# Placement of the fold-map set-up in the Vector engine's side schedule for the second block's modulation vectors

A Trainium2 kernel in raw Bass, reviewed for correctness before it was run.

## The reference

~~~python
import math
import jax, jax.numpy as jnp
from jax import lax
import numpy as np
D_MODEL = 2048
BATCH = 1
SEQ = 256
DEPTH = 1
N_BRANCHES = 3
POOL_WINDOWS = (2, 4, 8, 16)
N_POOL_GROUPS = 4
POOL_DIM = D_MODEL // 2
POOL_GROUP_DIM = POOL_DIM // N_POOL_GROUPS
CONV_DIM = D_MODEL // 2
CONV_WIDTH = 3
N_HEADS = 8
HEAD_DIM = 128
N_KV_HEADS = 2
GROUP = N_HEADS // N_KV_HEADS
ATTN_DIM = N_HEADS * HEAD_DIM
IDX_HEADS = 16
IDX_DIM = 64
TOPK_MAX = 256
Q_BLOCK = 128
NUM_BUCKETS = 32
MAX_EXACT = NUM_BUCKETS // 2
MAX_DISTANCE = 128
BRANCH_DIM = D_MODEL // 2
MLP_HIDDEN = 4 * D_MODEL
NORM_EPS = 1e-6
IN_SPLITS = (POOL_DIM, CONV_DIM, CONV_DIM, CONV_DIM, ATTN_DIM, N_KV_HEADS * HEAD_DIM,
             N_KV_HEADS * HEAD_DIM, IDX_HEADS * IDX_DIM, IDX_DIM, IDX_HEADS)
IN_WIDTH = sum(IN_SPLITS)
def _split_points():
    pts, acc = [], 0
    for w in IN_SPLITS[:-1]:
        acc += w
        pts.append(acc)
    return pts
def rmsnorm(x, g):
    xf = x.astype(jnp.float32)
    y = xf * lax.rsqrt(jnp.mean(jnp.square(xf), axis=-1, keepdims=True) + NORM_EPS)
    return (y * g.astype(jnp.float32)).astype(x.dtype)
def t5_bucket(dist):
    n = jnp.maximum(dist, 0)
    nf = jnp.maximum(n, 1).astype(jnp.float32)
    large = MAX_EXACT + (jnp.log(nf / MAX_EXACT) / math.log(MAX_DISTANCE / MAX_EXACT)
                         * (NUM_BUCKETS - MAX_EXACT)).astype(jnp.int32)
    large = jnp.minimum(large, NUM_BUCKETS - 1)
    return jnp.where(n < MAX_EXACT, n, large)
def pool_mixer(u, pool_w, pool_scale):
    B, S, _ = u.shape
    ug = u.astype(jnp.float32).reshape(B, S, N_POOL_GROUPS, POOL_GROUP_DIM)
    c0 = jnp.concatenate([jnp.zeros((B, 1, N_POOL_GROUPS, POOL_GROUP_DIM), jnp.float32),
                          jnp.cumsum(ug, axis=1)], axis=1)
    t = jnp.arange(S)
    win = jnp.array(POOL_WINDOWS, jnp.int32)
    lo = jnp.maximum(t[:, None] + 1 - win[None, :], 0)
    g_ar = jnp.arange(N_POOL_GROUPS)[None, :]
    window_sum = c0[:, 1:] - c0[:, lo, g_ar]
    cnt = (t[:, None] + 1 - lo).astype(jnp.float32)[None, :, :, None]
    d = window_sum / cnt - ug
    y = jnp.einsum('bsgc,gcd->bsgd', d, pool_w.astype(jnp.float32))
    return (y.reshape(B, S, POOL_DIM) * pool_scale.astype(jnp.float32)).astype(u.dtype)
def conv_mixer(u, gate_c, gate_b, conv_w):
    z = gate_c * u
    y = lax.conv_general_dilated(z, conv_w[:, None, :], window_strides=(1,),
                                 padding=[(CONV_WIDTH - 1, 0)],
                                 dimension_numbers=('NWC', 'WIO', 'NWC'),
                                 feature_group_count=CONV_DIM)
    return gate_b * y
def sparse_attention(q, k, v, q_idx, k_idx, w_idx, rel_bias):
    B, S = q.shape[0], q.shape[1]
    topk = min(TOPK_MAX, S // 4)
    nblk = S // Q_BLOCK
    key_pos = jnp.arange(S)
    k_idx32 = k_idx.astype(jnp.float32)
    table = rel_bias.astype(jnp.float32)
    def to_blocks(a):
        return jnp.moveaxis(a.reshape((B, nblk, Q_BLOCK) + a.shape[2:]), 1, 0)
    def block_fn(args):
        qb, qib, wb, blk = args
        q_pos = blk * Q_BLOCK + jnp.arange(Q_BLOCK)
        dots = jnp.einsum('bthd,bsd->bths', qib.astype(jnp.float32), k_idx32)
        score = jnp.einsum('bth,bths->bts', wb.astype(jnp.float32) * IDX_HEADS ** -0.5,
                           jax.nn.relu(dots))
        causal = key_pos[None, :] <= q_pos[:, None]
        score = jnp.where(causal[None], score, -jnp.inf)
        _, idx = lax.top_k(score, topk)
        k_sel = jax.vmap(lambda kb, ib: kb[ib])(k, idx)
        v_sel = jax.vmap(lambda vb, ib: vb[ib])(v, idx)
        qg = qb.reshape(B, Q_BLOCK, N_KV_HEADS, GROUP, HEAD_DIM).astype(jnp.float32)
        logits = jnp.einsum('btgrd,btkgd->btgrk', qg, k_sel.astype(jnp.float32)) * HEAD_DIM ** -0.5
        dist = q_pos[None, :, None] - idx
        bias = table[t5_bucket(dist)]
        bias = bias.reshape(B, Q_BLOCK, topk, N_KV_HEADS, GROUP).transpose(0, 1, 3, 4, 2)
        logits = jnp.where((dist >= 0)[:, :, None, None, :], logits + bias, -jnp.inf)
        p = jax.nn.softmax(logits, axis=-1)
        o = jnp.einsum('btgrk,btkgd->btgrd', p, v_sel.astype(jnp.float32))
        return o.reshape(B, Q_BLOCK, ATTN_DIM).astype(q.dtype)
    out = lax.map(block_fn, (to_blocks(q), to_blocks(q_idx), to_blocks(w_idx),
                             jnp.arange(nblk, dtype=jnp.int32)))
    return jnp.moveaxis(out, 0, 1).reshape(B, S, ATTN_DIM)
def first_inputs(seed: int = 0) -> dict:
    key = jax.random.key(seed)
    ks = jax.random.split(key, 13)
    def nrm(k, shape, scale):
        return jax.random.normal(k, shape, jnp.float32) * scale
    return {
        'x': nrm(ks[0], (BATCH, SEQ, D_MODEL), 1.0),
        'norm_gains': 1.0 + nrm(ks[1], (DEPTH, 4, D_MODEL), 0.05),
        'w_in': nrm(ks[2], (DEPTH, D_MODEL, IN_WIDTH), D_MODEL ** -0.5),
        'pool_w': nrm(ks[3], (DEPTH, N_POOL_GROUPS, POOL_GROUP_DIM, POOL_GROUP_DIM), POOL_GROUP_DIM ** -0.5),
        'pool_scale': 1.0 + nrm(ks[4], (DEPTH, POOL_DIM), 0.05),
        'conv_w': nrm(ks[5], (DEPTH, CONV_WIDTH, CONV_DIM), CONV_WIDTH ** -0.5),
        'rel_bias': nrm(ks[6], (NUM_BUCKETS, N_HEADS), 0.5),
        'w_branch': nrm(ks[7], (DEPTH, N_BRANCHES, BRANCH_DIM, D_MODEL), BRANCH_DIM ** -0.5),
        'w_gate': nrm(ks[8], (DEPTH, D_MODEL, N_BRANCHES * D_MODEL), D_MODEL ** -0.5),
        'b_gate': nrm(ks[9], (DEPTH, N_BRANCHES, D_MODEL), 0.1),
        'w_out': nrm(ks[10], (DEPTH, D_MODEL, D_MODEL), D_MODEL ** -0.5),
        'w_up': nrm(ks[11], (DEPTH, D_MODEL, MLP_HIDDEN), D_MODEL ** -0.5),
        'w_down': nrm(ks[12], (DEPTH, MLP_HIDDEN, D_MODEL), MLP_HIDDEN ** -0.5),
    }
def first_block(x, norm_gains, w_in, pool_w, pool_scale, conv_w, rel_bias, w_branch,
              w_gate, b_gate, w_out, w_up, w_down):
    B, S, D = x.shape
    pts = _split_points()
    for l in range(DEPTH):
        g = norm_gains[l]
        h = rmsnorm(x, g[0])
        proj = h @ w_in[l]
        (u_pool, u_conv, c_gate, b_gate_conv, q, k, v, qi, ki, wi) = jnp.split(proj, pts, axis=-1)
        y_pool = pool_mixer(u_pool, pool_w[l], pool_scale[l])
        y_conv = conv_mixer(u_conv, c_gate, b_gate_conv, conv_w[l])
        y_attn = sparse_attention(q.reshape(B, S, N_HEADS, HEAD_DIM),
                                  k.reshape(B, S, N_KV_HEADS, HEAD_DIM),
                                  v.reshape(B, S, N_KV_HEADS, HEAD_DIM),
                                  qi.reshape(B, S, IDX_HEADS, IDX_DIM), ki, wi, rel_bias)
        branches = jnp.stack([y_pool, y_conv, y_attn], axis=2)
        up = jnp.einsum('bsnc,ncd->bsnd', branches, w_branch[l])
        gates = jax.nn.sigmoid((h @ w_gate[l]).reshape(B, S, N_BRANCHES, D) + b_gate[l])
        mixed = jnp.sum(gates * up, axis=2) @ w_out[l]
        x = x + rmsnorm(mixed, g[1])
        h = rmsnorm(x, g[2])
        m = jnp.square(jax.nn.relu(h @ w_up[l])) @ w_down[l]
        x = x + rmsnorm(m, g[3])
    return x
CTX_LEN = 256
GRID_W = 64
ATT_W = (3 * D_MODEL) // 4
N_Q_HEADS = ATT_W // HEAD_DIM
N_KV_HEADS_2 = 4
Q_PER_KV = N_Q_HEADS // N_KV_HEADS_2
KV_W = N_KV_HEADS_2 * HEAD_DIM
FNET_W = D_MODEL // 4
N_FNET_GROUPS = 4
FNET_GROUP = FNET_W // N_FNET_GROUPS
ROPE_THETA = 10000.0
ROPE_AXIS_DIM = HEAD_DIM // 2
ROPE_NFREQ = ROPE_AXIS_DIM // 2
EPS = 1e-6
OFF_Q = 0
OFF_K = OFF_Q + ATT_W
OFF_V = OFF_K + KV_W
OFF_ZA = OFF_V + KV_W
OFF_UB = OFF_ZA + ATT_W
OFF_ZB = OFF_UB + FNET_W
OFF_GA = OFF_ZB + FNET_W
OFF_GB = OFF_GA + D_MODEL
IN_W = OFF_GB + D_MODEL
R_ZA = 0
R_UB = OFF_UB - OFF_ZA
R_ZB = OFF_ZB - OFF_ZA
R_GA = OFF_GA - OFF_ZA
R_GB = OFF_GB - OFF_ZA
def _rmsnorm(x, g):
    xf = x.astype(jnp.float32)
    y = xf * lax.rsqrt(jnp.mean(xf * xf, axis=-1, keepdims=True) + EPS)
    return (y * g.astype(jnp.float32)).astype(x.dtype)
def _modulate(h, shift, scale):
    return h * (1 + scale) + shift
def _heads(p, lo, n_heads):
    b, n, _ = p.shape
    return p[..., lo:lo + n_heads * HEAD_DIM].reshape(b, n, n_heads, HEAD_DIM)
def _axial_rope_tables(n_tokens):
    rows = n_tokens // GRID_W
    row_pos = jnp.repeat(jnp.arange(rows, dtype=jnp.float32), GRID_W)
    col_pos = jnp.tile(jnp.arange(GRID_W, dtype=jnp.float32), rows)
    inv = ROPE_THETA ** (-jnp.arange(ROPE_NFREQ, dtype=jnp.float32) / ROPE_NFREQ)
    ang = jnp.stack([row_pos[:, None] * inv, col_pos[:, None] * inv], axis=1)
    return jnp.cos(ang), jnp.sin(ang)
def _rope(x, cos, sin):
    b, n, h, _ = x.shape
    xf = x.astype(jnp.float32).reshape(b, n, h, 2, 2, ROPE_NFREQ)
    x1, x2 = xf[..., 0, :], xf[..., 1, :]
    cc, ss = cos[None, :, None], sin[None, :, None]
    out = jnp.stack([x1 * cc - x2 * ss, x2 * cc + x1 * ss], axis=-2)
    return out.reshape(b, n, h, HEAD_DIM).astype(x.dtype)
def _attention(q, k, v):
    b, n = q.shape[:2]
    nblk = n // Q_BLOCK
    qb = q.reshape(b, nblk, Q_BLOCK, N_KV_HEADS_2, Q_PER_KV, HEAD_DIM).transpose(1, 0, 2, 3, 4, 5)
    def block(qi):
        s = jnp.einsum('bqhgd,bkhd->bhgqk', qi, k, preferred_element_type=jnp.float32)
        w = jax.nn.softmax(s, axis=-1).astype(v.dtype)
        return jnp.einsum('bhgqk,bkhd->bqhgd', w, v)
    o = lax.map(block, qb)
    return o.transpose(1, 0, 2, 3, 4, 5).reshape(b, n, ATT_W)
def _fourier_mix(u):
    b, n, _ = u.shape
    ug = u.astype(jnp.float32).reshape(b, n, N_FNET_GROUPS, FNET_GROUP)
    y = jnp.fft.fftn(ug, axes=(1, 3), norm="ortho").real
    return y.reshape(b, n, FNET_W).astype(u.dtype)
def _merge(p_rest, attn, w_pa, w_pb, w_o):
    z_a = p_rest[..., R_ZA:R_UB]
    u_b = p_rest[..., R_UB:R_ZB]
    z_b = p_rest[..., R_ZB:R_GA]
    g_a = jax.nn.sigmoid(p_rest[..., R_GA:R_GB])
    g_b = jax.nn.sigmoid(p_rest[..., R_GB:])
    y_a = (attn * jax.nn.silu(z_a)) @ w_pa
    y_b = (_fourier_mix(u_b) * jax.nn.silu(z_b)) @ w_pb
    return (g_a * y_a + g_b * y_b) @ w_o
def second_inputs(seed: int = 0) -> dict:
    key = jax.random.key(seed)
    ks = jax.random.split(key, 16)
    f32 = jnp.float32
    nrm = lambda k, shape, s: jax.random.normal(k, shape, f32) * s
    return {
        "x": nrm(ks[0], (BATCH, SEQ, D_MODEL), 1.0),
        "c": nrm(ks[1], (BATCH, D_MODEL), 1.0),
        "ctx": nrm(ks[2], (BATCH, CTX_LEN, D_MODEL), 1.0),
        "c_ctx": nrm(ks[3], (D_MODEL,), 1.0),
        "w_ada": nrm(ks[4], (DEPTH, D_MODEL, 3 * D_MODEL), D_MODEL ** -0.5),
        "b_ada": nrm(ks[5], (DEPTH, 3 * D_MODEL), 0.01),
        "norm_g": 1.0 + nrm(ks[6], (DEPTH, D_MODEL), 0.01),
        "w_in": nrm(ks[7], (DEPTH, D_MODEL, IN_W), D_MODEL ** -0.5),
        "q_norm_g": 1.0 + nrm(ks[8], (DEPTH, HEAD_DIM), 0.01),
        "k_norm_g": 1.0 + nrm(ks[9], (DEPTH, HEAD_DIM), 0.01),
        "w_proj_a": nrm(ks[10], (DEPTH, ATT_W, D_MODEL), ATT_W ** -0.5),
        "w_proj_b": nrm(ks[11], (DEPTH, FNET_W, D_MODEL), FNET_W ** -0.5),
        "w_out": nrm(ks[12], (DEPTH, D_MODEL, D_MODEL), D_MODEL ** -0.5),
        "final_g": 1.0 + nrm(ks[13], (D_MODEL,), 0.01),
    }
def second_block(x, c, ctx, c_ctx, w_ada, b_ada, norm_g, w_in, q_norm_g, k_norm_g,
              w_proj_a, w_proj_b, w_out, final_g):
    n_lat = x.shape[1]
    cos, sin = _axial_rope_tables(n_lat)
    q_scale = HEAD_DIM ** -0.5
    silu_c = jax.nn.silu(c)
    silu_cc = jax.nn.silu(c_ctx)
    xs, cs = x, ctx
    for l in range(DEPTH):
        last = l == DEPTH - 1
        w_l = w_in[l]
        shift, scale, gate = jnp.split(silu_c @ w_ada[l] + b_ada[l], 3, axis=-1)
        shift_c, scale_c, gate_c = jnp.split(silu_cc @ w_ada[l] + b_ada[l], 3, axis=-1)
        h = _modulate(_rmsnorm(xs, norm_g[l]), shift[:, None], scale[:, None])
        hc = _modulate(_rmsnorm(cs, norm_g[l]), shift_c, scale_c)
        pc_kv = hc @ w_l[:, OFF_K:OFF_ZA]
        kc = _rmsnorm(_heads(pc_kv, 0, N_KV_HEADS_2), k_norm_g[l])
        vc = _heads(pc_kv, KV_W, N_KV_HEADS_2)
        p = h @ w_l
        q = _rope(_rmsnorm(_heads(p, OFF_Q, N_Q_HEADS), q_norm_g[l]), cos, sin) * q_scale
        k = _rope(_rmsnorm(_heads(p, OFF_K, N_KV_HEADS_2), k_norm_g[l]), cos, sin)
        v = _heads(p, OFF_V, N_KV_HEADS_2)
        attn = _attention(q, jnp.concatenate([k, kc], axis=1), jnp.concatenate([v, vc], axis=1))
        y = _merge(p[..., OFF_ZA:], attn, w_proj_a[l], w_proj_b[l], w_out[l])
        new_xs = xs + gate[:, None] * y
        if not last:
            qc = _rmsnorm(_heads(hc @ w_l[:, OFF_Q:OFF_K], 0, N_Q_HEADS), q_norm_g[l]) * q_scale
            attn_c = _attention(qc, kc, vc)
            yc = _merge(hc @ w_l[:, OFF_ZA:], attn_c, w_proj_a[l], w_proj_b[l], w_out[l])
            cs = cs + gate_c * yc
        xs = new_xs
    return _rmsnorm(xs, final_g)
def setup_inputs(seed=0):
    out = dict(first_inputs(seed))
    for name, value in second_inputs(seed + 1).items():
        if name != "x":
            out[name + "_2"] = value
    return out
def reference(
    x, norm_gains, w_in, pool_w, pool_scale, conv_w, rel_bias, w_branch, w_gate, b_gate, w_out,
    w_up, w_down, c_2, ctx_2, c_ctx_2, w_ada_2, b_ada_2, norm_g_2, w_in_2, q_norm_g_2,
    k_norm_g_2, w_proj_a_2, w_proj_b_2, w_out_2, final_g_2,
):
    x = first_block(
        x, norm_gains, w_in, pool_w, pool_scale, conv_w, rel_bias, w_branch, w_gate, b_gate,
        w_out, w_up, w_down,
    )
    return second_block(
        x, c_2, ctx_2, c_ctx_2, w_ada_2, b_ada_2, norm_g_2, w_in_2, q_norm_g_2, k_norm_g_2,
        w_proj_a_2, w_proj_b_2, w_out_2, final_g_2,
    )
_drawn_inputs = setup_inputs
def setup_inputs(seed=0):
    import zlib
    import numpy as np
    out = dict(_drawn_inputs(seed))
    spreads = {}
    factors = {'ctx_2': 5.758,
     'b_ada_2': 8.0,
     'norm_g_2': 8.0,
     'q_norm_g_2': 8.0,
     'k_norm_g_2': 8.0,
     'final_g_2': 5.563}
    for name, (base, spread) in spreads.items():
        noise = np.random.default_rng([zlib.crc32(name.encode()), seed]).standard_normal(out[name].shape)
        drawn = base * np.exp(spread * noise) if base else spread * noise
        out[name] = __import__('jax').numpy.asarray(drawn.astype(out[name].dtype))
    for name, factor in factors.items():
        out[name] = (out[name] * factor).astype(out[name].dtype)
    return out
~~~

## The kernel before

This version failed with a data race:

~~~text
RaceCondition: Single-core race (core 0)
WRITE(quart_118) without proper synchronization with prior op WRITE(oneh_116) that updates s_oneh to 16, but this WRITE only waited on s_oneh >= 0. The prior op is SDMA packets on SWDGE queue 0 (qPoolDynamic) engines 0,1,2,3,4,5,6,7,8,9,10,11,12,13,14,15 (#0 on engine 0).
Prior Instruction I-1938 :  PL DMACopy wait:S[s_raw0]>=16 out=[dt.float32@oneh_116_set:[[384, 32], [1, 384]]] in=[dt.float32@in_k_onehot_set:[[384, 32], [1, 384]]] queue=qPoolDynamic mode=Copy oob_is_err=True cce_op=AluOpType.bypass single_packet=False ant_dge_precooked=False  update:S[s_oneh]+=16
Current Instruction I-22554 : DVE TensorReduce out=[dt.float32@quart_118_set:[[256, 128], [1, 32]]] in=[dt.float32@ident_80_set:[[128, 128], [1, 32], [32, 4]]] op=AluOpType.add axis=AxisListType.X  update:S[s_dve_step]++1
~~~

Parts that the change does not touch are left out, as marked.

~~~python
import math
from collections import defaultdict
from contextlib import ExitStack
import numpy as np
import concourse.bass as bass
from concourse import mybir
from concourse.alu_op_type import AluOpType as ALU
ACT = mybir.ActivationFunctionType
AX = mybir.AxisListType.X
F32 = mybir.dt.float32
F32R = mybir.dt.float32r
D = 2048
EPS = 1e-6
KC = 2
NRAW = 5
NSPL = 4
AHEAD = 3
ATT_SCALE = 128 ** -0.5
BIG = 1e30
SKEW = 128 * 513 + 384
def constants():
    t = np.arange(256)
    onehot = np.zeros((32, 384), np.float32)
    for j in range(384):
        d = 255 - j
        if d >= 0:
            b = d if d < 16 else min(16 + int(math.log(d / 16) / math.log(8) * 16), 31)
            onehot[b, j] = 1.0
    cm = np.where(t[None, :] <= t[:, None], 0.0, -BIG)
    cm = cm.reshape(2, 128, 256).transpose(1, 0, 2).reshape(128, 512)
    inv = np.float32(10000.0) ** (-np.arange(32, dtype=np.float32) / np.float32(32))
    ang = np.stack([(t // 64).astype(np.float32)[:, None] * inv, (t % 64).astype(np.float32)[:, None] * inv], 1)
    co, si = np.cos(ang.astype(np.float64)), np.sin(ang.astype(np.float64))
    rc = np.tile(np.stack([co, co], 2).reshape(256, 128), (1, 4))
    rs = np.tile(np.stack([-si, si], 2).reshape(256, 128), (1, 4))
    rc = rc.reshape(2, 128, 512).transpose(1, 0, 2).reshape(128, 1024)
    rs = rs.reshape(2, 128, 512).transpose(1, 0, 2).reshape(128, 1024)
    a = 2 * np.pi * (np.outer(t, t[:128]) % 256) / 256
    cs = np.concatenate([np.cos(a), np.sin(a)], 1).reshape(128, 2 * 256)
    d = np.arange(128)
    b = 2 * np.pi * (np.outer(d, d) % 128) / 128
    cd = np.concatenate([np.cos(b), -np.sin(b)], 1) / math.sqrt(256 * 128)
    f = {"k_ident": np.eye(128), "k_recip": np.tile(1.0 / np.arange(1, 17), (128, 1)), "k_onehot": onehot, "k_cm": cm, "k_rc": rc, "k_rs": rs,
         "k_cs": cs, "k_cd": cd}
    return {n: np.ascontiguousarray(v, dtype=np.float32) for n, v in f.items()}
RELEASES = {"copy": 2, "kk": 2, "vw": 2, "pool": 2, "cu": 2, "cc": 2, "cb": 2, "gate": 4, "br": 2, "wo": 2, "up": 2, "dn": 2,
            "qk": 2, "v": 2, "silu": 2, "gate2": 4, "pb": 2, "pa": 2, "o2": 2}
class Job:
    def __init__(self, name, mode, x, w, cols, ep, arg=None, nkt=16, kt0=0, wk0=0, fresh=False):
        self.name, self.mode, self.x, self.cols, self.ep, self.arg = name, mode, x, cols, ep, arg
        self.nkt, self.kt0, self.fresh = nkt, kt0, fresh
        self.w = w.rearrange("(k p) n -> p k n", p=128)[:, wk0:wk0 + nkt, :]
        self.n = sum(c[1] for c in cols)
class Steps:
    def __init__(self, sem):
        self.sem, self.n = sem, 0
    def up(self):
        self.n += 1
        return 1
def job_list(a):
    w_in, w_in2 = a["w_in"][0], a["w_in_2"][0]
    wbr, wg = a["w_branch"][0], a["w_gate"][0]
    def blk(c0):
        return [(c0, 512)]
    jobs = [Job("qi0", "W", "x0", w_in, blk(5632), "copy", fresh=True),
            Job("qi1", "W", "x0", w_in, blk(6144), "copy"),
            Job("kk", "W", "x0", w_in, [(5120, 256), (6656, 64), (6656, 64)], "kk"),
            Job("vw", "T", "x0", w_in, [(5376, 256), (6720, 16)], "vw"),
            Job("pool0", "W", "x0", w_in, blk(0), "pool", 0),
            Job("pool1", "W", "x0", w_in, blk(512), "pool", 1)]
    for b in range(2):
        jobs += [Job(f"cu{b}", "W", "x0", w_in, blk(1024 + 512 * b), "cu", b),
                 Job(f"cc{b}", "W", "x0", w_in, blk(2048 + 512 * b), "cc", b),
                 Job(f"cb{b}", "W", "x0", w_in, blk(3072 + 512 * b), "cb", b)]
    jobs += [Job("q0", "W", "x0", w_in, blk(4096), "copy"), Job("q1", "W", "x0", w_in, blk(4608), "copy")]
    for n, x, k0 in ((0, "pool", 0), (1, "conv", 8), (2, "ya", 0)):
        for c in range(4):
            jobs += [Job(f"g{n}{c}", "W", "x0", wg, blk(2048 * n + 512 * c), "gate", (n, c)),
                     Job(f"b{n}{c}", "W", x, wbr[n], blk(512 * c), "br", (n, c), nkt=8, kt0=k0, fresh=c == 0)]
    jobs += [Job(f"wo{c}", "T", "mix", a["w_out"][0], blk(512 * c), "wo", c, fresh=c == 0) for c in range(4)]
    jobs += [Job("kc", "T", "ctx", w_in2, blk(1536), "qk", ("kc", 0), fresh=True)]
    for b in range(4):
        jobs += [Job(f"up{b}{c}", "W", "x1", a["w_up"][0], blk(2048 * b + 512 * c), "up", (b, c), fresh=b + c == 0) for c in range(4)]
        jobs += [Job(f"dn{b}{c}", "T", f"hid{b}", a["w_down"][0], blk(512 * c), "dn", (b, c), wk0=16 * b, fresh=c == 0) for c in range(4)]
    jobs += [Job("vc", "T", "ctx", w_in2, blk(2048), "v", "vc"),
             Job("k", "T", "x2", w_in2, blk(1536), "qk", ("k", 0), fresh=True),
             Job("vx", "T", "x2", w_in2, blk(2048), "v", "vx"),
             Job("qq0", "T", "x2", w_in2, blk(0), "qk", ("q", 0)),
             Job("za0", "W", "x2", w_in2, blk(2560), "silu", 0),
             Job("qq1", "T", "x2", w_in2, blk(512), "qk", ("q", 1)),
             Job("za1", "W", "x2", w_in2, blk(3072), "silu", 4),
             Job("ub", "T", "x2", w_in2, blk(4096), "v", "ub"),
             Job("zb", "W", "x2", w_in2, blk(4608), "silu", 12),
             Job("qq2", "T", "x2", w_in2, blk(1024), "qk", ("q", 2)),
             Job("za2", "W", "x2", w_in2, blk(3584), "silu", 8)]
    def g2(c):
        return [Job(f"ga{c}", "W", "x2", w_in2, blk(5120 + 512 * c), "gate2", ("a", c)),
                Job(f"gb{c}", "W", "x2", w_in2, blk(7168 + 512 * c), "gate2", ("b", c)),
                Job(f"pb{c}", "W", "four", a["w_proj_b_2"][0], blk(512 * c), "pb", c, nkt=4, kt0=12, fresh=c == 0)]
    def pa(c):
        return [Job(f"pa{c}", "W", "att", a["w_proj_a_2"][0], blk(512 * c), "pa", c, nkt=12, fresh=c == 0)]
    jobs += g2(0) + g2(1) + pa(0) + pa(1) + g2(2) + pa(2) + g2(3) + pa(3)
    jobs += [Job(f"o2{c}", "T", "mg", a["w_out_2"][0], blk(512 * c), "o2", c, fresh=c == 0) for c in range(4)]
    return jobs
def program(nc, a, out, scratch_e, scratch_x):
    ctx = ExitStack()
    with ctx:
        ctx.enter_context(nc.allow_low_precision("float32 values are kept in two exact float32r parts"))
        jobs = job_list(a)
        chunks, of, given = [], {}, [0, 0]
        for i, j in enumerate(jobs):
            of[j.name] = j
            j.pair, j.first = i % 2, len(chunks)
            chunks += [(j, k) for k in range(0, j.nkt, KC)]
            j.end = len(chunks)
            j.before = given[j.pair]
            given[j.pair] += RELEASES[j.ep]
            j.after = given[j.pair]
        NQ = len(chunks)
        ends = {j.end - 1: j for j in jobs}
        ada_after = defaultdict(list)
        n = 0
        for q in (list(range(of["qi1"].first + 2, of["vw"].first, 3)) + list(range(of["pool0"].first, NQ, 3)))[:13] + list(range(of["q0"].first + 2, NQ, 3))[:51]:
            ada_after[q].append(n)
            n += 1
        for q in list(range(of["ga1"].first + 3, NQ, 3))[:31] + [of["ga1"].first + 99]:
            ada_after[q].append(n)
            n += 1
        loads = []
        ada_at = {}
        for q in range(NQ):
            loads.append(("w", q))
            for i in ada_after[q]:
                ada_at[i] = q
                loads.append(("ada", i))
        pe_at, act_at, dve_at = defaultdict(list), defaultdict(list), defaultdict(list)
        def side(table, q, part, *arg):
            table[q].append((part, arg))
        side(pe_at, 5, "vectors_b")
        side(dve_at, 6, "vectors_b", 0)
        side(act_at, 6, "vectors_b")
        side(dve_at, 7, "vectors_b", 1)
        for u in range(2, 8):
            side(pe_at, u - 1, "turn_x", u)
        for u in range(3, 8):
            side(act_at, u - 2, "turn_x", u)
            side(dve_at, u - 2, "turn_x", u)
        side(pe_at, of["vw"].end + 1, "bias_row")
        side(dve_at, of["vw"].end + 2, "bias_row")
        units = [(1, par, i) for par in range(2) for i in range(4)] + [(0, par, i) for par in range(2) for i in range(2)]
        for u in range(12):
            q = of["vw"].end + 1 + 4 * (u // 2)
            side(pe_at, q, "index_dots", u)
            side(act_at, q + 1, "index_relu", u)
            side(dve_at, q + 1 + 2 * (u % 2), "index_sum", u)
        for tt in range(2):
            for r in range(4):
                side(dve_at, of["vw"].end + 25 + 4 * tt + r, "top_rounds", tt, r)
        for g in range(4):
            q = of["vw"].end + 11 + 4 * g
            side(dve_at, q, "pool_window", g)
            side(pe_at, q + 2, "pool_weight", g)
            side(act_at, q + 3, "pool_scale", g)
            side(dve_at, q + 3, "pool_low", g)
        for b in range(2):
            for c in range(4):
                side(dve_at, of[f"cc{b}"].end + 1 + c, "conv_taps", b, c)
        for i in range(4):
            q = of["q1"].end + 2 + 10 * i
            for h in (2 * i, 2 * i + 1):
                side(pe_at, q, "scores1", h)
                side(dve_at, q + 1, "softmax1_max", h)
                side(act_at, q + 1, "softmax1_exp", h)
                side(dve_at, q + 2, "softmax1_scale", h)
                side(pe_at, q + 5, "turn1", h)
                side(act_at, q + 6, "turn1", h)
                side(pe_at, q + 8, "values1", h)
                side(act_at, q + 9, "values1", h)
                side(dve_at, q + 9, "values1", h)
        side(dve_at, 20, "fold_map")
        for j in range(8):
            for f in range(2):
                side(dve_at, ada_at[8 * j + 7] - 2 + f, "ada_quarters", j, f)
        side(pe_at, ada_at[63] + 2, "ada_fold")
        side(dve_at, ada_at[63] + 3, "ada_columns")
        for tt in range(2):
            side(dve_at, of["wo3"].end + tt, "x1_add", tt)
        for tt in range(2):
            q = of["wo0"].first + 3 + 2 * tt
            side(act_at, q, "ctx_square", tt)
            side(dve_at, q, "row_var", 1, tt)
            side(dve_at, q + 1, "row_norm", 1, tt)
            q = of["wo3"].end + 1 + tt
            side(act_at, q, "x1_square", tt)
            side(dve_at, q, "row_var", 2, tt)
            side(dve_at, q + 1, "row_norm", 2, tt)
            q = of["dn33"].end + 1 + tt
            side(dve_at, q, "mlp_add", tt)
            q = of["dn33"].end + 2 + tt
            side(act_at, q, "x2_square", tt)
            side(dve_at, q, "row_var", 3, tt)
            side(dve_at, q + 1, "row_norm", 3, tt)
        for s, q0, n in ((1, of["wo0"].first + 9, 1), (2, of["kc"].first + 6, 2), (3, of["vc"].first + 7, 2)):
            for i in range(8):
                side(pe_at, q0 + i // 4 * (4 // n), "turn_x", 8 * s + i)
                side(act_at, q0 + i // n, "turn_x", 8 * s + i)
                side(dve_at, q0 + i // n, "turn_x", 8 * s + i)
        for s, name in enumerate(("kc", "k", "qq0", "qq1", "qq2")):
            q = of[name].end
            for tt in range(2):
                side(act_at, q + tt, "scale_qk", s, tt)
                if s:
                    side(dve_at, q + tt, "rotate", s, tt)
                side(pe_at, q + (7 if s == 3 else 6 if s == 4 else 5), "turn_qk", s, tt)
                side(act_at, q + (7 if s == 3 else 6 if s == 4 else 5), "turn_qk", s, tt)
        heads2 = [of["za0"].first + 6, of["qq1"].first + 5, of["za1"].end, of["zb"].first + 1, of["ga0"].first + 3, of["ga0"].first + 10]
        for i in range(6):
            q = heads2[i]
            for h in (2 * i, 2 * i + 1):
                side(pe_at, q, "scores2", h)
                side(dve_at, q + 1, "softmax2_max", h)
                side(act_at, q + 1, "softmax2_exp", h)
                side(dve_at, q + 1, "softmax2_scale", h)
                side(pe_at, q + 3, "turn2", h)
                side(act_at, q + 4, "turn2", h)
                side(pe_at, q + 6, "values2", h)
                side(dve_at, q + 7, "values2", h)
                side(act_at, q + 7, "values2", h)
        for g in range(4):
            q = of["zb"].end + 2 + 3 * g
            side(pe_at, q, "fourier_t", g)
            side(act_at, q + 1, "fourier_t", g)
            if g:
                side(act_at, q + 1, "fourier_d", g - 1)
            side(pe_at, q + 3, "fourier_d", g)
            dve_at[q + 4].insert(0, ("fourier_d", (g,)))
            if g == 3:
                side(act_at, q + 4, "fourier_d", g)
        top = [(nc.sbuf_base + 63) // 64 * 64]
        def at(name, shape, off, dt=F32):
            return nc.alloc_sbuf_tensor_at(name, shape, dt, offset=off)
        def sb(name, shape, dt=F32):
            size = 4 * int(np.prod(shape[1:]))
            t = at(name, shape, top[0], dt)
            top[0] += (size + 31) // 32 * 32
            return t
        raw = [sb(f"raw{i}", [128, KC, 512]) for i in range(NRAW)]
        def line(shift):
            top[0] += (shift - top[0]) % 256
            return top[0]
        def split_buffers(name, stand):
            w = {"T": [], "W": []}
            for i in range(NSPL):
                o = line(64)
                for mode, shift in (("T", 0), ("W", stand)):
                    w[mode].append(at(f"{name}{mode}{i}", [128, KC, 512], o + shift, F32R))
                top[0] = o + stand + 4 * KC * 512
            return w
        whi, wlo = split_buffers("whi", 64), split_buffers("wlo", 192)
        op0_at = line(64)
        op0h, op0l = sb("op0h", [128, 16, 256], F32R), sb("op0l", [128, 16, 256], F32R)
        op1_at = line(64)
        op1h, op1l = sb("op1h", [128, 16, 256], F32R), sb("op1l", [128, 16, 256], F32R)
        tmp = [sb(f"tmp{i}", [128, 512]) for i in range(6)]
        ident = sb("ident", [128, 128])
        vat = sb("vat", [128, 112])
        vbt = sb("vbt", [128, 114])
        csil = sb("csil", [128, 32])
        abt = sb("abt", [128, 32, 2])
        acol = sb("acol", [128, 16, 2])
        quad = sb("quad", [128, 4])
        a5 = tmp[5]
        gqk = sb("gqk", [128, 2, 128])
        mhalf = sb("mhalf", [128, 4])
        recip = sb("recip", [128, 16])
        stat = sb("stat", [128, 420])
        ss_all = sb("ss_all", [128, 3, 2, 4])
        big = line(64)
        assert big + 72 * 1024 <= nc.sbuf_usable_end, (big, nc.sbuf_usable_end)
        def bg(name, shape, kb, dt=F32):
            return at(name, shape, big + int(kb * 1024), dt)
        qb = bg("qb", [128, 8, 256], 0)
        kt1 = bg("kt1", [128, 2, 256], 8)
        kid = bg("kid", [128, 256], 10)
        v1 = bg("v1", [128, 2, 256], 11)
        wi = bg("wi", [128, 2, 16], 13)
        bt = bg("bt", [128, 8, 256], 14)
        pu = [bg("pu0", [128, 4, 264], 14), bg("pu1", [128, 4, 264], 48)]
        wsum = [bg("wsum0", [128, 2, 264], 18.25), bg("wsum1", [128, 2, 264], 28)]
        sc = bg("sc", [128, 2, 256], 22)
        wk = bg("wk", [128, 2, 256], 24)
        mk = bg("mk", [128, 2, 256], 26)
        mx = bg("mx", [128, 16, 256], 28)
        cu = bg("cu", [128, 4, 256], 32)
        pw = bg("pw", [128, 4, 2, 256], 36)
        junk0 = bg("junk0", [128, 2048], 36)
        cz = bg("cz", [128, 4, 258], 44)
        gt = [bg(f"gt{i}", [128, 4, 256], 44 + 4 * i) for i in range(2)]
        x0 = bg("x0", [128, 2, 2048], 52)
        yah, yal = bg("yah", [128, 8, 256], 52, F32R), bg("yal", [128, 8, 256], 60, F32R)
        cm = bg("cm", [128, 2, 256], 68)
        oneh = bg("oneh", [128, 384], 70)
        vst = bg("vst", [128, 128], 71.5)
        quart = bg("quart", [128, 8, 2, 16], 70.5)
        foldm = bg("foldm", [128, 128], 71.5)
        vsu = bg("vsu", [128, 128], 44)
        erow = bg("erow", [128, 384], 22)
        ktc = bg("ktc", [128, 4, 256], 0)
        vc = bg("vc", [128, 2, 512], 4)
        X = bg("X", [128, 2, 2048], 8)
        macc = bg("macc", [128, 2, 2048], 24)
        hch, hcl = bg("hch", [128, 16, 256], 40, F32R), bg("hcl", [128, 16, 256], 56, F32R)
        g1b = bg("g1b", [128, 2048], 0)
        ctxs = at("ctxs", [128, 2, 2048], op0_at)
        ctxj = at("ctxj", [128, 2048], op0_at + 16384)
        zs = bg("zs", [128, 16, 256], 8)
        qt = bg("qt", [128, 12, 256], 24)
        ktx = bg("ktx", [128, 4, 256], 36)
        vx = bg("vx", [128, 2, 512], 40)
        rct = bg("rct", [128, 2, 512], 44)
        rst = bg("rst", [128, 2, 512], 48)
        ub = bg("ub", [128, 2, 512], 52)
        cst = bg("cst", [128, 2, 256], 56)
        cdt = bg("cdt", [128, 2, 128], 60)
        rot = [bg(f"rot{i}", [128, 512], 61 + 2 * i) for i in range(4)]
        mgh, mgl = bg("mgh", [128, 16, 256], 24, F32R), bg("mgl", [128, 16, 256], 40, F32R)
        ga = [bg(f"ga{i}", [128, 4, 256], 56 + 4 * i) for i in range(2)]
        gb = [bg(f"gb{i}", [128, 4, 256], 64 + 4 * i) for i in range(2)]
        gbc = bg("gbc", [128, 2048], 0)
        X2 = bg("X2", [128, 2, 2048], 8)
        fgb = at("fgb", [128, 2048], op1_at)
        hi_of = {"x0": op0h, "x1": op0h, "x2": op0h, "pool": op1h, "conv": op1h, "mix": op1h, "hid0": op1h, "hid1": op1h, "hid2": op1h,
                 "hid3": op1h, "att": op1h, "four": op1h, "ya": yah, "ctx": hch, "mg": mgh}
        lo_of = {"x0": op0l, "x1": op0l, "x2": op0l, "pool": op1l, "conv": op1l, "mix": op1l, "hid0": op1l, "hid1": op1l, "hid2": op1l,
                 "hid3": op1l, "att": op1l, "four": op1l, "ya": yal, "ctx": hcl, "mg": mgl}
        columns = {}
        used = [0]
        def col(name, n=2):
            if name not in columns:
                columns[name] = used[0]
                used[0] += n
                assert used[0] <= 420
            return stat[:, columns[name]:columns[name] + n]
        bank = [ctx.enter_context(nc.psum_tensor(f"ps{i}", [128, 512], F32)) for i in range(8)]
        def pair_of(job):
            return bank[2 * job.pair], bank[2 * job.pair + 1]
        def half(ps):
            return ps[:, :].rearrange("p (k t) -> p k t", k=2)
        def sem(name):
            return ctx.enter_context(nc.semaphore("s_" + name))
        s_raw = [sem(f"raw{i}") for i in range(NRAW)]
        s_hi, s_lo, s_pe = sem("chunk_high"), sem("chunk_low"), sem("chunk_done")
        s_pair = [sem("pair0_read"), sem("pair1_read")]
        s_ada, s_adam, s_adav, s_a5 = sem("ada_block"), [sem("gate_summed0"), sem("gate_summed1")], sem("gate_added"), sem("gate_bias")
        s_adaq, s_adaf = sem("ada_quarters"), sem("ada_folded")
        s_acol = sem("ada_columns")
        s_dve = sem("dve_step")
        s_const = sem("pool_constants")
        s_x = [sem(f"x_rows{i}") for i in range(2)]
        s_va, s_vb, s_ident = sem("vectors_a"), sem("vectors_b"), sem("ident")
        s_vst, s_vat, s_vsu, s_vbt, s_csig, s_csil = sem("va_turned"), sem("vat"), sem("vb_turned"), sem("vbt"), sem("c_sigmoid"), sem("c_silu")
        s_cm, s_gqk, s_oneh, s_relb, s_pm, s_pw = sem("cm"), sem("gqk"), sem("oneh"), sem("rel_bias"), sem("recip"), sem("pw")
        s_sumsq, s_var, s_rstd, s_rows = sem("row_squares"), sem("variance"), sem("rstd"), sem("rows_normed")
        s_x0n, s_x0a, s_o2first = sem("x0_rows_normed"), sem("x0_rows_scaled"), sem("o2_first_rows")
        s_zero, s_turn0, s_x0hi, s_oper0, s_lo0 = sem("zeros"), sem("x_turned_first"), sem("x0_high"), sem("x_operand_first"), sem("chunk_low_first")
        s_turn, s_turned, s_oper = sem("x_turned"), sem("x_scaled"), sem("x_operand")
        s_skew, s_erow, s_erow_v, s_erow_w, s_bt = sem("bias_copies"), sem("bias_row"), sem("bias_row_read"), sem("bias_row_stored"), sem("bias_table")
        s_idx, s_idxr, s_idxs, s_mk = sem("index_dots"), sem("index_relu"), sem("index_sum"), sem("mask")
        s_v1 = sem("v1")
        s_winr, s_pwm, s_psc, s_phi, s_plo = sem("pool_window"), sem("pool_weight"), sem("pool_scaled"), sem("pool_high"), sem("pool_operand")
        s_cy, s_chi, s_clo = sem("conv_taps"), sem("conv_high"), sem("conv_operand")
        s_sc1, s_max1, s_exp1, s_p1, s_tr1, s_trr1, s_av1, s_yhi, s_ya = (
            sem("scores1"), sem("max1"), sem("exp1"), sem("prob1"), sem("prob1_turned"), sem("prob1_read"), sem("values1"), sem("ya_high"), sem("ya_operand"))
        s_brm, s_mixv, s_mixh, s_mix = sem("branch_summed"), sem("mix_value"), sem("mix_high"), sem("mix_operand")
        s_ctxin, s_xr, s_g1b = [sem("ctx_rows0"), sem("ctx_rows1")], sem("x_again"), sem("g1b")
        s_wosq, s_x1 = sem("wout_square"), sem("x1_rows")
        s_hsq, s_hhi, s_hid = sem("hidden_square"), sem("hidden_high"), sem("hidden_operand")
        s_gain = [sem("gain0"), sem("gain1")]
        s_gained, s_dnsq, s_x2 = sem("gain_used"), sem("down_square"), sem("x2_rows")
        s_xw, s_xr2 = sem("x2_stored"), sem("x2_again")
# ... lines 381 to 397 left out
        QK = ("kc", "k", "qq0", "qq1", "qq2")
        SILU = ("za0", "za1", "zb", "za2")
        ROWS = ("x0", "ctx", "x1", "x2")
# ... lines 401 to 450 left out
        def _(pool):
# ... lines 452 to 490 left out
            for i in range(4):
                t, c = i // 2, 1024 * (i % 2)
                pool.wait_ge(s_pe, of["g23"].end + 2 * i)
                pool.dma_start(ctxs[:, t, c:c + 1024], a["ctx_2"][0, 128 * t:128 * t + 128, c:c + 1024]).then_inc(s_ctxin[t], 16)
            rstd("ctx", 0)
# ... lines 496 to 503 left out
            for c in range(4):
                if c >= 2:
                    pool.wait_ge(s_gained, c - 1)
                else:
                    pool.wait_ge(s_pe, of["dn23"].end)
                src = a["norm_gains"][0, 3:4, 512 * c:512 * c + 512].partition_broadcast(128).rearrange("p a n -> p (a n)")
                pool.dma_start(tmp[c % 2][:, :], src).then_inc(s_gain[c % 2], 16)
# ... lines 511 to 515 left out
            rstd("x2", 1)
            pool.wait_ge(s_pe, of["vc"].end)
            pool.dma_start(rct[:, :, :], a["k_rc"].rearrange("p (t n) -> p t n", t=2)).then_inc(s_rope, 16)
            pool.dma_start(rst[:, :, :], a["k_rs"].rearrange("p (t n) -> p t n", t=2)).then_inc(s_rope, 16)
# ... lines 520 to 538 left out
            ada_sum(10)
            pool.wait_ge(s_pe, of["pa3"].end)
            pool.dma_start(fgb[:, :], a["final_g_2"].partition_broadcast(128)).then_inc(s_fgb, 16)
            ada_sum(11)
# ... lines 543 to 803 left out
        def _(act):
# ... lines 805 to 865 left out
            def softmax1_exp(h):
                p, st = tmp[2 + 2 * (h % 2)], col(f"a1_{h}", 8)
                act.wait_ge(s_max1, h + 1)
                for tt in range(2):
                    L = p[:, 0:128] if tt == 0 else p[:, 128:384]
# ... lines 871 to 962 left out
            def ep_br(job, b0, b1):
# ... lines 964 to 966 left out
                if c == 0:
                    act.wait_ge(s_pe, of["b13"].end)
                for i in range(2):
                    k = 4 * c + 2 * i
# ... lines 971 to 977 left out
            def ep_up(job, b0, b1):
# ... lines 979 to 988 left out
                for i in range(2):
                    u, k = 8 * blk + 2 * c + i, 4 * c + 2 * i
                    if u == 0:
                        act.wait_ge(s_pe, of["wo3"].end)
                    elif c == 0 and i == 0:
                        act.wait_ge(s_pe, of[f"dn{blk - 1}3"].end)
                    act.wait_ge(s_hsq, u + 1)
                    act.activation(op1h[:, k:k + 2, :], half(tmp[2 + u % 4]), ACT.Copy).then_inc(s_hhi, 1)
# ... lines 997 to 1054 left out
            def ep_o2(job, b0, b1):
# ... lines 1056 to 1066 left out
                if c == 3:
# ... lines 1068 to 1072 left out
                    act.dma_start(out[0, 128:256, 0:768], x).then_inc(s_out[4], 16)
            eps = {"copy": ep_copy, "kk": ep_kk, "vw": ep_vw, "pool": ep_pool, "cu": ep_cu, "cb": ep_cb, "gate": ep_gate, "br": ep_br,
                   "wo": ep_wo, "up": ep_up, "dn": ep_dn, "qk": ep_qk, "v": ep_v, "silu": ep_silu, "gate2": ep_gate2, "pa": ep_pa, "o2": ep_o2}
            for t in range(2):
# ... lines 1077 to 1099 left out
        def _(v):
# ... lines 1101 to 1157 left out
            def turn_x(u):
# ... lines 1159 to 1164 left out
                if u == 8:
                    v.wait_ge(s_pe, of["b23"].end)
                v.wait_ge(s_turned, u - 7)
                v.tensor_copy(h, x).then_inc(own.sem, own.up())
# ... lines 1169 to 1181 left out
            def index_sum(u):
# ... lines 1183 to 1185 left out
                if u == 0:
                    v.wait_ge(s_erow_w, 16)
                    v.wait_ge(s_pair[of["vw"].pair], of["vw"].after)
                v.wait_ge(s_idxr, u + 1)
                for j in range(nh):
# ... lines 1191 to 1289 left out
            def values1(h):
                v.wait_ge(s_yhi, h + 1)
                v.tensor_tensor(yal[:, h, :], bank[4 + h % 2][:, 0:256], yah[:, h, :].bitcast(F32), ALU.subtract).then_inc(s_ya, 1)
            def fold_map():
                v.wait_ge(s_ident, 16)
                v.tensor_reduce(quad[:, :], ident[:, :].rearrange("p (g i) -> p g i", g=4), AX, ALU.add).then_inc(own.sem, own.up())
# ... lines 1296 to 1385 left out
            parts = {"vectors_b": vectors_b, "bias_row": bias_row, "index_sum": index_sum, "top_rounds": top_rounds, "pool_window": pool_window, "pool_low": pool_low, "conv_taps": conv_taps,
                     "softmax1_max": softmax1_max, "softmax1_scale": softmax1_scale, "values1": values1, "fold_map": fold_map, "ada_quarters": ada_quarters,
                     "ada_columns": ada_columns, "row_var": row_var, "row_norm": row_norm, "turn_x": turn_x, "x1_add": x1_add, "mlp_add": mlp_add,
                     "rotate": rotate, "softmax2_max": softmax2_max, "softmax2_scale": softmax2_scale, "values2": values2, "fourier_d": fourier_d}
# ... lines 1390 to 1540 left out
            def ep_o2_last(job, b0, b1):
# ... lines 1542 to 1571 left out
                v.wait_ge(own.sem, own.n)
                v.wait_ge(s_pe, job.end)
                columns(1)
                v.wait_ge(s_o2sq, 9)
# ... lines 1576 to 1579 left out
                v.tensor_scalar(X2[:, 1, 768:1536], X2[:, 1, 768:1536], rs, None, ALU.mult).then_inc(s_fin, 1)
            eps = {"copy": ep_copy, "vw": ep_vw, "cc": ep_cc, "cb": ep_cb, "br": ep_br, "wo": ep_wo, "up": ep_up, "dn": ep_dn, "qk": ep_qk,
                   "silu": ep_silu, "pb": ep_pb, "pa": ep_pa, "o2": ep_o2}
            def x0_var(tt):
# ... lines 1584 to 1624 left out
_INS = ["x", "norm_gains", "w_in", "pool_w", "pool_scale", "conv_w", "rel_bias", "w_branch", "w_gate", "b_gate",
        "w_out", "w_up", "w_down", "c_2", "ctx_2", "c_ctx_2", "w_ada_2", "b_ada_2", "norm_g_2", "w_in_2",
        "q_norm_g_2", "k_norm_g_2", "w_proj_a_2", "w_proj_b_2", "w_out_2", "final_g_2"]
def kernel(**inputs):
# ... lines 1629 to 1634 left out
    for name, v in given.items():
        arrays[f"in_{name}"] = v
        aps[name] = nc.dram_tensor(f"in_{name}", v.shape, mybir.dt.from_np(v.dtype), kind="ExternalInput").ap()
    out = nc.dram_tensor("out_dram", (1, 256, D), F32, kind="ExternalOutput").ap()
    se = nc.dram_tensor("scratch_e", (8, SKEW + 384), F32).ap()
    sx = nc.dram_tensor("scratch_x", (256, D), F32).ap()
# ... lines 1641 to 1644 left out
~~~

## The change

The second block's shift and scale vectors are summed in 32-partition quarters on the Vector engine. The Tensor engine later folds them with a 0/1 matrix, `foldm`, and `quad` serves as a companion mask; both masks are derived from `ident`. The scratch for the fold matrix lies in `quart`, which shares bytes with the one-hot table `oneh`. The change moves `fold_map` from chunk 20 to five chunks after `vw`, past the step in which `oneh` is used for the relative-bias row.

~~~diff
--- before.py
+++ after.py
@@ -176,9 +176,9 @@
                 side(act_at, q + 6, "turn1", h)
                 side(pe_at, q + 8, "values1", h)
                 side(act_at, q + 9, "values1", h)
                 side(dve_at, q + 9, "values1", h)
-        side(dve_at, 20, "fold_map")
+        side(dve_at, of["vw"].end + 5, "fold_map")
         for j in range(8):
             for f in range(2):
                 side(dve_at, ada_at[8 * j + 7] - 2 + f, "ada_quarters", j, f)
         side(pe_at, ada_at[63] + 2, "ada_fold")
~~~

## The check

The check is the build for the chip, then a run in the instruction-level simulator with its race detector on. The run must end, and the outputs must be finite and agree with the reference within bounds. The ways it can end:

A. it passes
B. a data race: two accesses to the same memory (SBUF, PSUM or DRAM) that nothing orders, a PSUM bank conflict among them
C. a semaphore race: a wait that different increments can meet, or an increment or clear that is not ordered with a wait and can change what the wait sees
D. deadlock or hang: instructions wait on each other for ever, whether the build finds the cycle, the simulator stops, or the run times out
E. NaN or inf turns up in an output or on the way
F. wrong values: finite, but they differ from the reference by more than the check allows
G. a read of memory that was never written or still holds another tile's data, or an access out of bounds
H. the build refuses the kernel: no space, an operand or instruction that the hardware rules do not allow, or a check of the builder such as low-precision accumulation
I. the chip stops the program with an error

## The review, before the run

**The reported race.** `oneh` is at 70 KB with 1536 bytes per partition, so it covers 70 to 71.5 KB. `quart` is at 70.5 KB with 8·2·16·4 = 1024 bytes, so it covers 70.5 to 71.5 KB and lies inside `oneh`. The old slot, chunk 20, came before anything on the Vector engine that had waited for the `oneh` load.

Each 16-tile job has eight chunks: qi0 0–7, qi1 8–15, kk 16–23, vw 24–31. So `of["vw"].end` is 32. `bias_row` runs on the Tensor engine at 33 and on the Vector engine at 34. The Vector part must wait for the Tensor product that reads `oneh`, and that product must wait for the load. `fold_map` now runs at 37 in the same Vector stream, so both the load and its reader come first. That pair looks closed.

**`foldm` over `vst`.** Both are at 71.5 KB. `vst` is turned before the loop begins, and by chunk 37 the Vector engine has waited for much later Tensor work. Safe.

**Readers of the results.** `foldm` is needed by `ada_fold` at `ada_at[63] + 2`. `q0.first` is 96, so `ada_at[63]` is 98 + 150 = 248, and the reader runs at 250. `ada_columns`, the natural reader of `quad`, runs at 251. Chunk 37 is early enough for both. `hcl` covers 56 to 72 KB and replaces this area, but its first turns start at `of["wo0"].first + 9` = 265. Safe.

**Other writers of `quart`.** This is the place that deserves the least trust. The first ada blocks sit at `range(of["qi1"].first + 2, of["vw"].first, 3)`, which gives 10, 13, 16, 19, 22. They continue from `pool0.first` with 32, 35, 38. Hence `ada_at[7]` is 38.

`side(dve_at, ada_at[8 * j + 7] - 2 + f, "ada_quarters", j, f)` therefore puts `ada_quarters(0, 0)` at 36 and `ada_quarters(0, 1)` at 37. The moved `fold_map` is also at 37. It is registered before that loop, so the Vector order is:

1. chunk 36: `ada_quarters(0, 0)`
2. chunk 37: `fold_map`
3. chunk 37: `ada_quarters(0, 1)`

The tool message shows what `fold_map` does to `quart`: a TensorReduce with `out=[dt.float32@quart_118_set:[[256, 128], [1, 32]]]` from `ident` regrouped as `[1, 32], [32, 4]`. That is 32 contiguous floats per partition, exactly one `j` slot (2·16), with no offset shown. Read as offset zero, it is `quart[:, 0, :, :]`.

At chunk 20 this scratch held no sums yet. At 37 it already holds the 16 sums for j = 0, f = 0. `fold_map` replaces them with a 0/1 pattern, and only the f = 1 half is written again.

After the fold over four quadrants, that half gives 4 where the column's index within 32 equals its block number, and 0 elsewhere. So 512 columns of one modulation vector lose their true values. They become sixteen 4s and 496 zeros before the bias. Everything stays finite, but the hidden rows of one stream are off in a quarter of their columns. The kernel carries two float32r parts to stay near fp32, so the bounds are unlikely to hide this.

**Doubts.** The body of `fold_map` is partly out of view. If the scratch is a later slot, such as j = 7, nothing is lost and the move is right. Also, two Vector writes of the same bytes may have no completion wait between them. If the detector counts same-engine write after write, it reports a race first.

**Counts.** `own.up()` is called in emission order, so moving the part renumbers its steps consistently. `s_ident` is long satisfied. No new wait on another engine is added, so no new cycle appears. Shapes and operands are unchanged, so the build should accept it. `quad` and `foldm` are both written before they are read, so NaN is unlikely.

Chances: A 0.24, B 0.17, C 0.02, D 0.02, E 0.02, F 0.48, G 0.03, H 0.01, I 0.01.

Forecast: F.

## The result

The version failed with a data race.

~~~text
RaceCondition: Single-core race (core 0)
WRITE(quart_118) without proper synchronization with prior op WRITE(quart_118) which is DVE instruction #115, but this WRITE is only synchronized with DVE instructions through #114.
Prior Instruction I-22632 : DVE TensorReduce wait:S[s_dve_step]>=29 out=[dt.float32@quart_118_set:[[256, 128], [1, 16]]] in=[dt.float32@ps6_set:[[512, 128], [32, 16], [1, 32]]] op=AluOpType.add axis=AxisListType.X  update:S[s_ada_quarters]++1
Current Instruction I-22637 : DVE TensorReduce out=[dt.float32@quart_118_set:[[256, 128], [1, 32]]] in=[dt.float32@ident_80_set:[[128, 128], [1, 32], [32, 4]]] op=AluOpType.add axis=AxisListType.X  update:S[s_dve_step]++1
~~~

## The repair

A later version passed the same check. Against the failing version:

~~~diff
--- before.py
+++ after.py
@@ -171,19 +171,19 @@
                 side(pe_at, q, "scores1", h)
                 side(dve_at, q + 1, "softmax1_max", h)
                 side(act_at, q + 1, "softmax1_exp", h)
                 side(dve_at, q + 2, "softmax1_scale", h)
                 side(pe_at, q + 5, "turn1", h)
                 side(act_at, q + 6, "turn1", h)
                 side(pe_at, q + 8, "values1", h)
                 side(act_at, q + 9, "values1", h)
                 side(dve_at, q + 9, "values1", h)
-        side(dve_at, of["vw"].end + 5, "fold_map")
+        side(dve_at, 20, "fold_map")
         for j in range(8):
             for f in range(2):
                 side(dve_at, ada_at[8 * j + 7] - 2 + f, "ada_quarters", j, f)
         side(pe_at, ada_at[63] + 2, "ada_fold")
         side(dve_at, ada_at[63] + 3, "ada_columns")
         for tt in range(2):
             side(dve_at, of["wo3"].end + tt, "x1_add", tt)
         for tt in range(2):
             q = of["wo0"].first + 3 + 2 * tt
@@ -293,19 +293,19 @@
         mx = bg("mx", [128, 16, 256], 28)
         cu = bg("cu", [128, 4, 256], 32)
         pw = bg("pw", [128, 4, 2, 256], 36)
         junk0 = bg("junk0", [128, 2048], 36)
         cz = bg("cz", [128, 4, 258], 44)
         gt = [bg(f"gt{i}", [128, 4, 256], 44 + 4 * i) for i in range(2)]
         x0 = bg("x0", [128, 2, 2048], 52)
         yah, yal = bg("yah", [128, 8, 256], 52, F32R), bg("yal", [128, 8, 256], 60, F32R)
         cm = bg("cm", [128, 2, 256], 68)
-        oneh = bg("oneh", [128, 384], 70)
+        oneh = bg("oneh", [128, 384], 30.25)
         vst = bg("vst", [128, 128], 71.5)
         quart = bg("quart", [128, 8, 2, 16], 70.5)
         foldm = bg("foldm", [128, 128], 71.5)
         vsu = bg("vsu", [128, 128], 44)
         erow = bg("erow", [128, 384], 22)
         ktc = bg("ktc", [128, 4, 256], 0)
         vc = bg("vc", [128, 2, 512], 4)
         X = bg("X", [128, 2, 2048], 8)
         macc = bg("macc", [128, 2, 2048], 24)
~~~

## Which parts matter

Each of these was run through the same check:

- only the part of the repair at lines 180 to 180 (from `side(dve_at, of["vw"].end + 5, "fold_map")`) of the failing version: failed with a data race ("RaceCondition: Single-core race (core 0) / WRITE(quart_118) without proper synchronization with prior op WRITE(oneh_116) that updates s_oneh to 16, but this WRITE only waited on s_oneh >= 0. The prior op is SDMA packets on SWDGE queue 0 (qPoolDynamic) engines 0,1,2,3,4,5,6,7,8,9,10,11,12,13,14,15 (#0 on engine 0). / Prior Instruction I-1938 :  PL DMACopy wait:S[s_raw0]>=16 out=[dt.float32@oneh_116_set:[[384, 32], [1, 384]]] in=[dt.float32@in_k_onehot_set:[[384, 32], [1, 384]]] queue=qPoolDynamic mode=Copy oob_is_err=True cce_op=AluOpType.bypass single_pa")
- only the part of the repair at lines 302 to 302 (from `oneh = bg("oneh", [128, 384], 70)`) of the failing version: failed with a data race, as before

## Why

**The fault.** `side(dve_at, of["vw"].end + 5, "fold_map")` moves a part that uses `quart` as scratch to a point where `quart` already holds live sums.

**The order of events.** Every job up to `vw` has 16 tiles, and `KC = 2`, so each has eight chunks and `of["vw"].end` is 32. The part now runs at chunk 37.

The first ada blocks are given to chunks 10, 13, 16, 19 and 22, then from `pool0.first` to 32, 35 and 38. So `ada_at[7]` is 38. The line `side(dve_at, ada_at[8 * j + 7] - 2 + f, "ada_quarters", j, f)` then puts `ada_quarters(0, 0)` at 36 and `ada_quarters(0, 1)` at 37. `fold_map` is registered first, so at 37 it comes between the two. The next group, j = 1, comes much later (`ada_at[15]` is 104), so only `ada_quarters(0, 0)` precedes it.

**How the message arises.** The prior instruction is a TensorReduce from `ps6` into 16 floats of `quart`, which increments `s_ada_quarters`. That fits `ada_quarters(0, 0)`. The current one is `fold_map`'s reduce of `ident` into 32 contiguous floats of `quart`. It carries no wait. The Vector engine had been synchronised only through #114, and the prior write is #115, so the detector sees two writes of the same bytes with nothing ordering their completion.

The missing wait is the smaller half. Even if the two writes land in order, at least some of the sums are overwritten by a pattern made from `ident`.

**The earlier fault.** At chunk 20 the same write raced the load of `oneh`. `oneh` covers 70 to 71.5 KB and `quart` 70.5 to 71.5 KB. At chunk 20 the Vector engine had not waited for that load (`s_oneh >= 0`). The move left the overlap in place and carried the write past the first use of `quart`.

**The repair.** It has two lines, and the runs of parts show that both are needed:

- `side(dve_at, 20, "fold_map")` puts the write 16 chunks before the first sum, so it no longer meets `ada_quarters(0, 0)`. Alone, it brings back the `oneh` race.
- `oneh = bg("oneh", [128, 384], 30.25)` takes the table out of `quart`'s bytes. Alone, it leaves `fold_map` at 37 and still fails with a data race.

At 30.25 KB the table ends at 31.75 KB. That is past `wsum1`, which ends at 30.0625 KB, and before `cu` at 32 KB. It does share bytes with `mx`, 28 to 44 KB, and with `macc`, `qt` and `mgh`, which start at 24 KB. The code that uses these is mostly not printed, but the repaired version passes.

**Cure or silence.** This is a cure. The scratch use now ends before the bytes are needed for sums, and no buffer under it has a load in flight. A wait added before `fold_map` at chunk 37 would probably quiet this message and still destroy the sums; not run.

**Not settled.** The offset of the 32 floats inside `quart`, and the rest of `fold_map`, are not printed. The message proves an overlap with an earlier sum but not how many values would be lost. The run stopped before any comparison, so the wrong output itself was never observed. The text of the race with only the `oneh` line applied is not printed either.

## On a chip

Yes, probably: by the code's order, `fold_map` writes over sums that `ada_quarters(0, 0)` has just stored, so modulation values would be wrong even with the two writes landing in order. This rests on the schedule and the tool message, not on a run. The Trainium skill's page "VectorE: DVE Perf Modes" says the engine's drain does not make a same-engine read-after-write safe, but gives no measurement for write after write.

## The review in hindsight

The review found the right place. It counted `ada_quarters(0, 0)` at 36 and `fold_map` at 37, and said the one overwrites the other in `quart`. It named the cause and chose another letter: F, where the check said B.

What went wrong is the weight given to "If the detector counts same-engine write after write, it reports a race first": the sentence was right, but it was left as a doubt at 0.17. That question decides which failure comes first, since a race stops the run before values are compared.

Two printed things bore on it. The earlier tool message shows `fold_map`'s reduce with an update and no wait at all. The code also waits on the engine's own steps, as in `v.wait_ge(own.sem, own.n)`, which suggests that program order on the Vector engine was not being relied on. Then `ada_quarters` at 36 and a write at 37 to the same bytes, with only `v.wait_ge(s_ident, 16)` printed ahead of it in `fold_map`, is most likely an unordered pair.

The doubt over a later slot such as j = 7 is answered by the message: the writes do overlap. Closing the `oneh` pair through the `bias_row` chain agrees with the new message, which no longer names `oneh`.

## What to carry to other kernels

When a part is moved later in a schedule to escape one race on a shared buffer, list every writer and reader of that buffer and count where each now falls. A buffer lent out as scratch must not be overwritten between its first real write and the last read of that data. If two tensors share bytes only by placement, moving one of them may be needed as well: here neither half of the repair passed alone. The detector here also reported two Vector writes of the same bytes with no completion wait between them, so look for such pairs; and a destructive overlap that is reported as a race needs more than a wait.
